# A change to a kernel

A Trainium2 kernel in Tile. Each change is traced through the code before it is run; then its result is given, and at the end why.

## The inputs

From the reference program:

~~~python
D_MODEL = 2048
BATCH = 1
SEQ = 256
DEPTH = 1
N_MIXERS = 4
MEM_LEN = 256
RMS_EPS = 1e-6
NEG = -1e30
BIG = 1e30
SSD_EXPAND = 2
SSD_D_INNER = SSD_EXPAND * D_MODEL
SSD_HEAD_DIM = 64
SSD_N_HEADS = SSD_D_INNER // SSD_HEAD_DIM
SSD_N_GROUPS = 8
SSD_HPG = SSD_N_HEADS // SSD_N_GROUPS
SSD_D_STATE = 128
SSD_CONV = 4
SSD_CHUNK = 128
SSD_CONV_DIM = SSD_D_INNER + 2 * SSD_N_GROUPS * SSD_D_STATE
SSD_IN_DIM = SSD_D_INNER + SSD_CONV_DIM + SSD_N_HEADS
NSA_HEAD_DIM = 128
NSA_N_HEADS = D_MODEL // NSA_HEAD_DIM
NSA_KV_GROUPS = 4
NSA_HPG = NSA_N_HEADS // NSA_KV_GROUPS
NSA_KV_DIM = NSA_KV_GROUPS * NSA_HEAD_DIM
NSA_CMP_BLOCK = 32
NSA_CMP_STRIDE = 16
NSA_CMP_HIDDEN = 256
NSA_SLC_BLOCK = 64
NSA_TOPK = 16
NSA_N_LOCAL = 2
NSA_WINDOW = 512
NSA_Q_BLOCK = 64
NSA_WIN_Q_BLOCK = 128
NSA_IN_DIM = NSA_N_HEADS * NSA_HEAD_DIM + 6 * NSA_KV_DIM + 3 * NSA_N_HEADS
SGU_CHUNK = 128
SGU_WIDTH = 2 * D_MODEL
SGU_GROUPS = 8
SGU_GROUP_DIM = SGU_WIDTH // SGU_GROUPS
XA_HEADS = 4
def setup_inputs(seed=0):
    out = dict(first_inputs(seed))
    for name, value in second_inputs(seed + 1).items():
        if name != "x":
            out[name + "_2"] = value
    return out
def setup_inputs(seed=0):
    import zlib
    import numpy as np
    out = dict(_drawn_inputs(seed))
    spreads = {}
    factors = {'ffn_conv_b': 3.42,
     'kv_norm_g_2': 8.0,
     'fgate_b_2': 64.0,
     'norm1_g_2': 5.354,
     'norm2_g_2': 8.0,
     'conv_b_2': 8.0,
     'final_g_2': 7.958}
    for name, (base, spread) in spreads.items():
        noise = np.random.default_rng([zlib.crc32(name.encode()), seed]).standard_normal(out[name].shape)
        drawn = base * np.exp(spread * noise) if base else spread * noise
        out[name] = __import__('jax').numpy.asarray(drawn.astype(out[name].dtype))
    for name, factor in factors.items():
        out[name] = (out[name] * factor).astype(out[name].dtype)
    return out
~~~

## The kernel

This version passes the check below. Parts that the changes do not touch are left out, as marked.

~~~python
import math
from contextlib import ExitStack
import concourse.bass as bass
import concourse.tile as tile
from concourse import mybir
from concourse._compat import with_exitstack
F32 = mybir.dt.float32
F32R = mybir.dt.float32r
I32 = mybir.dt.int32
AF = mybir.ActivationFunctionType
ALU = mybir.AluOpType
AX = mybir.AxisListType
PSUM = bass.MemoryType.PSUM
P = 128
T = 256
D = 2048
KD = D // P
SLAB = 1024
BPS = SLAB // P
KCM = 8
EPS = 1e-6
NEG = -1e30
SSD_INNER = 4096
SSD_G = 8
SSD_H = 64
SSD_DIN = SSD_INNER + 2 * 1024
FFN_H = 5632
NF = FFN_H // P
N_BUCKETS = 32
MAX_DISTANCE = 128
def _cols(c0, n=P):
    return [(c0, n, 0)]
def outer(kt, n):
    return [(k, j) for k in range(kt) for j in range(n)]
def staggered(ks, n, tail=4):
    head, last = ks[: len(ks) - tail], ks[len(ks) - tail :]
    return [(k, j) for k in head for j in range(n)] + [(k, j) for j in range(n) for k in last]
OUT = (range(0, 5), range(5, 11), range(11, 16))
MIX_ORDER = [8, 9, 10, 11] + list(range(8)) + [12, 13, 14, 15]
def make_plan():
    plan = []
    def add(name, src, chunks, order):
        plan.append((name, src, chunks, order))
    def add_out(pre, src, ks, tail):
        for i, r in enumerate(OUT):
            add(f"{pre}{i}", src, [_cols(c * P) for c in r], staggered(ks, len(r), tail))
    B0, C0, X0 = SSD_INNER + 4096, SSD_INNER + 5120, SSD_INNER
    dt_cols = [(SSD_INNER + SSD_DIN, SSD_H, 0)]
    add("s0", "ssd_w_in", [dt_cols, _cols(B0), _cols(C0), _cols(X0)], outer(KD, 4))
    for g in range(SSD_G):
        for j in range(0 if g else 1, 4):
            add(f"xs{g}_{j}", "ssd_w_in", [_cols(X0 + (4 * g + j) * P)], outer(KD, 1))
        if g:
            add(f"B{g}", "ssd_w_in", [_cols(B0 + g * P)], outer(KD, 1))
            add(f"C{g}", "ssd_w_in", [_cols(C0 + g * P)], outer(KD, 1))
        for j in range(4):
            add(f"z{g}_{j}", "ssd_w_in", [_cols((4 * g + j) * P)], outer(KD, 1))
    add_out("so", "ssd_w_out", list(range(32)), 4)
    add("xk", "xa_w_kv", [_cols(h * P) for h in range(4)], outer(KD, 4))
    add("xq", "xa_w_q", [_cols(h * P) for h in range(4)], outer(KD, 4))
    for i, r in enumerate(((0, 1), (2, 3))):
        add(f"xv{i}", "xa_w_kv", [_cols(512 + c * P) for c in r], outer(KD, 2))
    add_out("xo", "xa_w_o", list(range(4)), 0)
    def ffn(pre, up, down):
        add(f"{pre}up0", up, [_cols(0), _cols(FFN_H), _cols(P), _cols(FFN_H + P)], outer(KD, 4))
        for c in range(2, NF):
            add(f"{pre}g{c}", up, [_cols(c * P)], outer(KD, 1))
            add(f"{pre}v{c}", up, [_cols(FFN_H + c * P)], outer(KD, 1))
        add_out(f"{pre}dn", down, list(range(NF)), 4)
    ffn("f", "ffn_w_up", "ffn_w_down")
    aq, akv, aiq = 0, 1024, 1280
    aik = 2304
    aiw, bq, bk, bv, bf = aik + 64, aik + 80, aik + 80 + 1024, aik + 80 + 2048, aik + 80 + 3072
    misc = [(aik, 64, 0), (aiw, 16, 64), (bf, 8, 96)]
    add("kv", "w_in_2", [_cols(akv), _cols(akv + P), misc, _cols(bk)], outer(KD, 4))
    for c in range(2):
        add(f"bv{c}", "w_in_2", [_cols(bv + (4 * c + j) * P) for j in range(4)], outer(KD, 4))
    for c in range(8):
        add(f"iq{c}", "w_in_2", [_cols(aiq + c * P)], outer(KD, 1))
    for h in range(8):
        add(f"uk{h}", "w_uk", [_cols(h * P)], outer(2, 1))
    for c in range(2):
        add(f"uv{c}", "w_uv", [_cols((4 * c + j) * P) for j in range(4)], outer(2, 4))
    for i in MIX_ORDER:
        if i >= 8:
            if i > 8:
                add(f"bk{i - 8}", "w_in_2", [_cols(bk + (i - 8) * P)], outer(KD, 1))
            add(f"bq{i - 8}", "w_in_2", [_cols(bq + (i - 8) * P)], outer(KD, 1))
        else:
            add(f"aq{i}", "w_in_2", [_cols(aq + i * P)], outer(KD, 1))
    add_out("wo", "w_o_2", MIX_ORDER, 4)
    ffn("s", "w_up_2", "w_down_2")
    return plan
PLAN = make_plan()
NBLK = sum(len(g[3]) for g in PLAN)
NSLAB = -(-NBLK // BPS)
PCOLS = {}
_n = 0
for _name, _w in (
    [(k, KD) for k in ("gpre0", "gpre1", "gpre2", "gpost0", "gpost1", "gpost2", "gmem",
                       "n1", "n2", "fin")]
    + [("scw", 4 * 48), ("scb", 48), ("sD", 32), ("sng", 32),
       ("fcw", 3 * 88), ("fcb", 88), ("gcw", 3 * 88), ("gcb", 88), ("kvg", 2), ("fgb", 8)]
):
    PCOLS[_name] = (_n, _w)
    _n += _w
NPAR = _n
@with_exitstack
def net(ctx: ExitStack, tc: tile.TileContext, A: dict, out: bass.AP, out_tm: bass.AP):
    nc = tc.nc
    V, S, G, TE = nc.vector, nc.scalar, nc.gpsimd, nc.tensor
    per = ctx.enter_context(tc.tile_pool(name="per", bufs=1, side="left"))
    dram = ctx.enter_context(tc.tile_pool(name="dram", bufs=1, space=bass.MemoryType.DRAM))
    top = ctx.enter_context(tc.tile_pool(name="top", bufs=1, side="right"))
    top.tile([P, 8], F32, tag="top", name="top")
    psum = ctx.enter_context(tc.tile_pool(name="psum", bufs=1, space=PSUM))
    banks = {}
    def psum_banks(acc):
        banks.update(acc=list(range(acc)), sm=list(range(acc, 8)))
    def bank(kind):
        b = banks[kind].pop(0)
        banks[kind].append(b)
        return psum.tile([P, 512], F32, tag=f"b{b}", name=kind, bufs=1)
    def acc_ps():
        return bank("acc")
    def sm_ps():
        return bank("sm")
    psum_banks(5)
    cst = per.tile([P, 4, P], F32, tag="cst", name="cst")
    par = per.tile([P, NPAR], F32, tag="par", name="par")
    ident, upper, later, causal = (cst[:, i, :] for i in range(4))
    ones = per.tile([P, P], F32, tag="ones", name="ones")
    def pc(name, i, rows=slice(0, P)):
        c0, w = PCOLS[name]
        assert i < w
        return par[rows, c0 + i : c0 + i + 1]
    raws, slabs = [], []
    LOADS, splits = 4, [4]
    ahead = {}
    pos = [0]
    gi = [0]
    def next_block(n=1):
        b = pos[0]
        pos[0] += n
        s, o = divmod(b, BPS)
        assert o + n <= BPS
        while len(raws) <= min(s + LOADS, NSLAB - 1):
            i = len(raws)
            raws.append(per.tile([P, SLAB], F32, tag="raw", name=f"raw{i}", bufs=5))
            if i in ahead:
                ahead[i]()
            step = SLAB // 2 if i == 0 else SLAB
            for c in range(0, SLAB, step):
                nc.sync.dma_start(raws[i][:, c : c + step], A["w"][i][:, c : c + step])
        while len(slabs) <= min(s + splits[0], NSLAB - 1):
            i = len(slabs)
            sp = per.tile([P, 2, SLAB], F32R, tag="split", name=f"sp{i}", bufs=5)
            step = SLAB // 2 if i == 0 else SLAB
            for c in range(0, SLAB, step):
                sl = slice(c, c + step)
                S.activation(sp[:, 0, sl], raws[i][:, sl], AF.Copy)
                V.tensor_tensor(sp[:, 1, sl], raws[i][:, sl], sp[:, 0, sl], op=ALU.subtract)
            slabs.append(sp)
            if i == 0:
                per.tile([P, 8], F32, tag="pad", name="pad")
        sp = slabs[s]
        return sp[:, 0, o * P : (o + n) * P], sp[:, 1, o * P : (o + n) * P]
    waiting = []
    def after(n, fn):
        waiting.append((pos[0] + n, fn))
    def due():
        while any(w[0] <= pos[0] for w in waiting):
            waiting.pop(min(range(len(waiting)), key=lambda i: waiting[i][0]))[1]()
    def take(name):
        g = PLAN[gi[0]]
        assert g[0] == name, (g[0], name)
        gi[0] += 1
        return len(g[2]), g[3]
    def proj(name, act, evac, mid=None, each=None, wide=True, early=0, delay=0):
        n, order = take(name)
        ps, left = {}, {}
        for k, j in order:
            left[j] = left.get(j, 0) + 1
        last = {j: left[j] for j in left}
        done, seen = [], set()
        rows = list(dict.fromkeys(k for k, _ in order))
        for k, j in order:
            i = rows.index(k)
            for r in rows[i : i + 1 + early] if early else ():
                act(r)
            hi, lo = next_block()
            a = act(k)
            if each is not None and k not in seen:
                each(k)
            seen.add(k)
            if j not in ps:
                ps[j] = acc_ps()
            first = left[j] == last[j]
            left[j] -= 1
            if wide:
                TE.matmul(ps[j], hi, a.rearrange("p a t -> p (a t)"), start=first, stop=False)
            else:
                for c in range(2):
                    TE.matmul(ps[j][:, :T], hi, a[:, c], start=first and c == 0, stop=False)
            TE.matmul(ps[j][:, :T], lo, a[:, 0], start=False, stop=left[j] == 0)
            due()
            if left[j] == 0:
                if mid is None:
                    evac(j, ps[j])
                else:
                    done.append(j)
        if mid is not None:
            finish = mid()
            def rest():
                finish()
                for j in done:
                    evac(j, ps[j])
            if delay:
                after(delay, rest)
            else:
                rest()
    def total(ps, rows=None, dst=None):
        b = per.tile([P, T], F32, tag="tb", name="tb", bufs=3)
        S.activation(b, ps[:, T:], AF.Copy)
        if dst is None:
            dst = per.tile([P, T], F32, tag="ts", name="ts", bufs=3)
        V.tensor_tensor(dst, ps[:, :T], b, op=ALU.add)
        if rows is not None:
            V.tensor_tensor(dst, dst, rows, op=ALU.mult)
        return dst
    def times(ps, rows):
        dst = per.tile([P, T], F32, tag="ts", name="ts", bufs=3)
        V.tensor_tensor(dst, ps[:, :T], rows, op=ALU.mult)
        return dst
    def proj_tm(name, act, evac):
        n, order = take(name)
        kt = order[-1][0] + 1
        ps = [acc_ps(), acc_ps()]
        for k in range(kt):
            hi, lo = next_block(n)
            a = act(k)
            for t in range(2):
                sl = slice(t * P, (t + 1) * P)
                TE.matmul(ps[t][:, : n * P], a[:, 0, sl], hi, start=k == 0, stop=False)
                TE.matmul(ps[t][:, : n * P], a[:, 0, sl], lo, start=False, stop=False)
                TE.matmul(ps[t][:, : n * P], a[:, 1, sl], hi, start=False, stop=k == kt - 1)
            due()
        for t in range(2):
            evac(t, ps[t][:, : n * P])
    def keep_warm(n, lhs, rhs):
        p = sm_ps()
        for _ in range(n):
            TE.matmul(p[:, : rhs.shape[-1]], lhs, rhs, start=True, stop=True)
    def row(name, bufs=3):
        return per.tile([P, T], F32, tag="row", name=name, bufs=bufs)
    def rstd_ps(sq, dim, eps, name, warm=(0, 0)):
        ps = sm_ps()
        for i, q in enumerate(sq):
            for t in range(2):
                TE.matmul(ps[:, t : t + 1], q[:, t * P : (t + 1) * P], ones[:, 0:1],
                          start=i == 0 and t == 0, stop=i == len(sq) - 1 and t == 1)
        if warm[0]:
            keep_warm(warm[0], ones, sq[-1][:, :P])
        def c2(n):
            return per.tile([P, 2], F32, tag=n, name=f"{name}_{n}", bufs=2)
        v, hv, y, t = c2("r_v"), c2("r_hv"), c2("r_y"), c2("r_t")
        V.tensor_scalar(v, ps[:, 0:2], 1.0 / dim, eps, op0=ALU.mult, op1=ALU.add)
        V.tensor_scalar(y.bitcast(I32), v.bitcast(I32), -0.5, float(0x5F3759DF),
                        op0=ALU.mult, op1=ALU.add)
        V.tensor_scalar(hv, v, -0.5, None, op0=ALU.mult)
        for _ in range(3):
            for i in range(2):
                c = slice(i, i + 1)
                V.scalar_tensor_tensor(t[:, c], y[:, c], hv[:, c], y[:, c],
                                       op0=ALU.mult, op1=ALU.mult)
            V.scalar_tensor_tensor(y, t, 1.5, y, op0=ALU.add, op1=ALU.mult)
        p2 = sm_ps()
        for i in range(2):
            TE.transpose(p2[:, i * P : (i + 1) * P], y[:, i : i + 1].broadcast_to([P, P]), ident)
        if warm[1]:
            keep_warm(warm[1], y[:, 0:1].broadcast_to([P, P]), ones)
        return y, p2[:, :T]
    def rstd(sq, dim, eps, name):
        y, ps = rstd_ps(sq, dim, eps, name)
        return y, to_row(ps, name)
    def to_row(ps, name):
        r = row(f"{name}_row")
        S.activation(r, ps, AF.Copy)
        return r
    def split(dst, src, gain=None):
        if gain is None:
            S.activation(dst[:, 0], src, AF.Copy)
            V.tensor_tensor(dst[:, 1], src, dst[:, 0], op=ALU.subtract)
        else:
            S.activation(dst[:, 0], src, AF.Copy, scale=gain)
            V.scalar_tensor_tensor(dst[:, 1], src, gain, dst[:, 0], op0=ALU.mult, op1=ALU.subtract)
    def htile(name):
        return per.tile([P, 2, T], F32R, tag="h", name=name, bufs=16)
    def fly(name):
        return per.tile([P, 2, T], F32R, tag="fly", name=name, bufs=6)
    class Squares:
        def __init__(self, name, n, alone=2):
            self.n, self.alone, self.i = n, alone, 0
            self.acc = [per.tile([P, T], F32, tag="sqa", name=f"{name}{c}", bufs=3)
                        for c in range(2)]
            self.tiles = list(self.acc) if n > 2 else []
        def add(self, src):
            i = self.i
            self.i += 1
            if i < 2 and self.n > 2:
                S.activation(self.acc[i], src, AF.Square)
                return
            q = per.tile([P, T], F32, tag="sq", name="sq", bufs=3)
            S.activation(q, src, AF.Square)
            if i >= self.n - self.alone:
                self.tiles.append(q)
            else:
                a = self.acc[i % 2]
                V.tensor_tensor(a, a, q, op=ALU.add)
        def rstd(self, *args):
            return rstd(self.sums(), *args)
        def sums(self):
            assert self.i == self.n
            return self.tiles
    def parts(tiles):
        return lambda k: tiles[k]
    def onfly(src, gain=None):
        have = {}
        def act(k):
            if k not in have:
                have[k] = fly(f"fly{k}")
                split(have[k], src(k), None if gain is None else gain(k))
            return have[k]
        return act
    yg_stack, ssd_stack = ExitStack(), ExitStack()
    sp = ssd_stack.enter_context(
        tc.tile_pool(name="ssd", bufs=1, side="left", reuse_waits="tile"))
    dta = sp.tile([P, 2, SSD_H], F32, tag="dta", name="dta")
    xin_stack = ExitStack()
    xin = xin_stack.enter_context(tc.tile_pool(name="xin", bufs=1, side="right"))
    x0 = [xin.tile([P, 2, T], F32, tag=f"x{i}", name=f"x{i}") for i in range(8)]
    assert PCOLS["gpre0"][0] == 0
    nc.sync.dma_start(par[:, :KD], A["par"][:, :KD])
    for i in range(8):
        ahead[i] = lambda i=i: nc.sync.dma_start(x0[i], A["x"][:, 2 * i : 2 * i + 2, :])
    V.memset(ones, 1.0)
    keep_warm(12, ones, ones)
    warm = per.tile([P, 1], F32, tag="warm", name="warm")
    S.activation(warm, ones[:, :1], AF.Tanh)
    ahead[8] = lambda: nc.sync.dma_start(cst, A["cst"])
    ahead[9] = lambda: nc.sync.dma_start(par[:, KD:], A["par"][:, KD:])
    ahead[10] = lambda: nc.sync.dma_start(dta, A["dta"])
    xh, st, s0 = [], {}, {}
    def x_part(k):
        if k == len(xh):
            xh.append(htile(f"xh{k}"))
            split(xh[k], x0[k // 2][:, k % 2, :], pc("gpre0", k))
        return xh[k]
    def x_norm():
        s = Squares("x0", KD)
        for k in range(KD):
            s.add(x0[k // 2][:, k % 2, :])
        def finish():
            st["col"], st["row"] = s.rstd(D, EPS, "x0")
        return finish
    proj("s0", x_part, lambda j, ps: s0.update({j: ps}), mid=x_norm, wide=False)
    xin_stack.close()
    c0, _ = PCOLS["scw"]
    half = per.tile([P, 32], F32, tag="half", name="half")
    V.memset(half, 0.5)
    G.tensor_tensor(par[:, c0 : c0 + 240], par[:, c0 : c0 + 240], half[:, :1].broadcast_to([P, 240]),
                    op=ALU.mult)
    def conv4_silu(dst, ps, c, narrow=True):
        u = (times if narrow else total)(ps, xrow)
        a = sp.tile([P, T], F32, tag="cv", name="cv", bufs=3)
        S.activation(a, u, AF.Identity, scale=pc("scw", 3 * 48 + c), bias=pc("scb", c))
        for sh in (1, 2, 3):
            V.scalar_tensor_tensor(a[:, sh:], u[:, : T - sh], pc("scw", (3 - sh) * 48 + c),
                                   a[:, sh:], op0=ALU.mult, op1=ALU.add)
        th = sp.tile([P, T], F32, tag="th", name="th", bufs=2)
        S.activation(th, a, AF.Tanh)
        V.scalar_tensor_tensor(dst, th, 1.0, a, op0=ALU.add, op1=ALU.mult)
    def z_gate(dst, ps):
        u = total(ps, xrow)
        th = sp.tile([P, T], F32, tag="th", name="thz", bufs=2)
        S.activation(th, u, AF.Tanh, scale=0.5)
        V.scalar_tensor_tensor(dst, th, 1.0, u, op0=ALU.add, op1=ALU.mult)
    def softplus(dst, x, tmp, sign):
        ab, e, r, s2, q = tmp
        V.tensor_scalar(ab, x, -1.0, None, op0=ALU.mult)
        V.tensor_tensor(ab, ab, x, op=ALU.min)
        S.activation(e, ab, AF.Exp)
        V.tensor_scalar(r, e, 2.0, None, op0=ALU.add)
        V.reciprocal(r, r)
        V.tensor_tensor(r, r, e, op=ALU.mult)
        V.tensor_tensor(s2, r, r, op=ALU.mult)
        V.tensor_scalar(q, s2, 2.0 / 17, None, op0=ALU.mult)
        for n in (15, 13, 11, 9, 7, 5, 3):
            V.scalar_tensor_tensor(q, q, 2.0 / n, s2, op0=ALU.add, op1=ALU.mult)
        V.scalar_tensor_tensor(q, q, 2.0, r, op0=ALU.add, op1=ALU.mult)
        V.tensor_scalar(ab, x, sign, 0.0, op0=ALU.mult, op1=ALU.max)
        V.tensor_tensor(dst, ab, q, op=ALU.add)
    dtm = sp.tile([P, 2, SSD_H], F32, tag="dtm", name="dtm")
    acs = sp.tile([P, 2, SSD_H], F32, tag="acs", name="acs")
    dte = sp.tile([P, SSD_H], F32, tag="dte", name="dte")
    csd = dram.tile([SSD_H, T], F32, name="csd")
    def steps(raw):
        n = SSD_H
        w = sp.tile([P, 8, 2, n], F32, tag="R", name="w", bufs=3)
        y = w[:, 5]
        p = sm_ps()
        for c in range(2):
            TE.transpose(p[:, c * n : (c + 1) * n], raw[:, c * P : (c + 1) * P], ident[:n, :n])
        for c in range(2):
            V.scalar_tensor_tensor(y[:, c], p[:, c * n : (c + 1) * n], st["col"][:, c : c + 1],
                                   dta[:, 0], op0=ALU.mult, op1=ALU.add)
        softplus(dtm, y, [w[:, c] for c in range(5)], 1.0)
        S.activation(dta[:, 1], dta[:, 1], AF.Exp)
        atm = sp.tile([P, 2, n], F32, tag="atm", name="atm")
        V.scalar_tensor_tensor(atm, dtm, -1.0, dta[:, 1].unsqueeze(1).broadcast_to([P, 2, n]),
                               op0=ALU.mult, op1=ALU.mult)
        return atm
    def decays(atm):
        n = SSD_H
        cs = sp.tile([n, T], F32, tag="R", name="cs", bufs=3)
        p = sm_ps()
        for c in range(2):
            TE.matmul(p[:n, c * P : (c + 1) * P], atm[:, c, :], upper, start=True, stop=True)
        V.tensor_copy(cs, p[:n, :T])
        nc.sync.dma_start(csd, cs)
        p = sm_ps()
        for c in range(2):
            TE.matmul(p[:, c * n : (c + 1) * n], upper, atm[:, c, :], start=True, stop=True)
        TE.matmul(p[:, 2 * n : 3 * n], later, atm[:, 0, :], start=True, stop=True)
        V.tensor_copy(acs.rearrange("p c h -> p (c h)"), p[:, : 2 * n])
        S.activation(dte, p[:, 2 * n : 3 * n], AF.Exp)
    def group_tiles(g):
        return (sp.tile([P, T], F32, tag="Bm", name=f"Bm{g}", bufs=2),
                sp.tile([P, T], F32, tag="Cm", name=f"Cm{g}", bufs=2),
                sp.tile([P, 4, T], F32, tag="xs", name=f"xs{g}", bufs=2))
    xrow = sp.tile([P, T], F32, tag="xrow", name="xrow")
    V.tensor_copy(xrow, st["row"])
    tiles0 = Bm, Cm, xs = group_tiles(0)
    dt_raw = sp.tile([SSD_H, T], F32, tag="dtr", name="dtr")
    S.activation(dt_raw, s0[0][:SSD_H, :T], AF.Copy)
    conv4_silu(Bm, s0[1], 32)
    conv4_silu(Cm, s0[2], 40)
    conv4_silu(xs[:, 0, :], s0[3], 0)
    atm = steps(dt_raw)
    for j in range(1, 4):
        proj(f"xs0_{j}", parts(xh), lambda _, ps: conv4_silu(xs[:, j, :], ps, j), wide=False)
    splits[0] = 1
    ygp = yg_stack.enter_context(
        tc.tile_pool(name="ygp", bufs=1, side="right", reuse_waits="tile"))
    yg = [ygp.tile([P, 4, T], F32, tag=f"yg{g}", name=f"yg{g}") for g in range(SSD_G)]
    ysq = Squares("ysq", 32)
    def scored(Bm, Cm):
        p = sm_ps()
        TE.matmul(p[:, :T], Bm[:, :P], Cm, start=True, stop=True)
        TE.matmul(p[:, T : 3 * P], Bm[:, P:], Cm[:, P:], start=True, stop=True)
        return p
    def scores_in(p):
        cb = sp.tile([P, 3, P], F32, tag="cb", name="cb", bufs=2)
        S.activation(cb[:, 1, :], p[:, P:T], AF.Copy)
        for c in (0, 2):
            V.tensor_tensor(cb[:, c, :], p[:, c * P : (c + 1) * P], upper, op=ALU.mult)
        return cb
    def masks(g, cb, M):
        def rows(c):
            m = sp.tile([P, 8, P], F32, tag="R", name=f"R{g}_{c}", bufs=3)
            src = csd[8 * g : 8 * g + 8, c * P : (c + 1) * P]
            nc.sync.dma_start(m, bass.AP(tensor=src.tensor, offset=src.offset,
                                         ap=[[0, P], [T, 8], [1, P]]))
            return m
        def within(c, m):
            for h in range(8):
                V.tensor_scalar(m[:, h, :], m[:, h, :], acs[:, c, 8 * g + h : 8 * g + h + 1], 0.0,
                                op0=ALU.subtract, op1=ALU.min)
            S.activation(m, m, AF.Exp)
            V.tensor_tensor(m, m, cb[:, 2 * c, :].unsqueeze(1).broadcast_to([P, 8, P]),
                            op=ALU.mult)
            return m
        def between():
            m = rows(1)
            e = sp.tile([P, 8, P], F32, tag="R", name=f"E{g}", bufs=3)
            S.activation(e, m, AF.Exp)
            V.tensor_tensor(e, e, cb[:, 1, :].unsqueeze(1).broadcast_to([P, 8, P]), op=ALU.mult)
            M.append(e)
            after(16, lambda: M.append(within(1, m)))
        M.append(within(0, rows(0)))
        after(16, between)
    def turned_xs(xs):
        ps = []
        for c in range(2):
            p = sm_ps()
            for j in range(4):
                TE.transpose(p[:, j * P : (j + 1) * P], xs[:, j, c * P : (c + 1) * P], ident)
            ps.append(p)
        return ps
    def steps_in(g, ps):
        xdt = []
        for c, p in enumerate(ps):
            xd = sp.tile([P, 8, 64], F32, tag="xdt", name="xdt", bufs=3)
# ... lines 504 to 507 left out
        xde = sp.tile([P, 8, 64], F32, tag="xde", name="xde", bufs=1)
# ... lines 509 to 525 left out
    def gated(g, xs, ps):
        for i, p in enumerate(ps):
            for j in (2 * i, 2 * i + 1):
                t = sp.tile([P, T], F32, tag="cv", name="yx", bufs=3)
                V.scalar_tensor_tensor(t, xs[:, j, :], pc("sD", 4 * g + j),
                                       p[:, (j % 2) * T : (j % 2 + 1) * T],
                                       op0=ALU.mult, op1=ALU.add)
                V.tensor_tensor(yg[g][:, j, :], t, yg[g][:, j, :], op=ALU.mult)
                ysq.add(yg[g][:, j, :])
    held = []
    def cluster(g, Bm, Cm, xs):
        back = held.pop() if held else None
        ps = results(*back) if back else None
        sc = scored(Bm, Cm)
        tx = turned_xs(xs)
        if back:
            gated(back[0], back[1], ps)
        xd = steps_in(g, tx)
        cb, M = scores_in(sc), []
        held.append((g, xs, M, xd))
        after(14, lambda: masks(g, cb, M))
    def last():
        g, xs, M, xd = held.pop()
        gated(g, xs, results(g, xs, M, xd))
# ... lines 550 to 570 left out
    xp = ctx.enter_context(tc.tile_pool(name="xp", bufs=1, side="left", reuse_waits="tile"))
    X = [xp.tile([P, 4, T], F32, tag=f"X{i}", name=f"X{i}") for i in range(4)]
    def m4tile(name):
        return xp.tile([P, 4, T], F32, tag="m", name=name, bufs=4)
    def of4(tiles, k):
        return tiles[k // 4][:, k % 4, :]
# ... lines 577 to 581 left out
    _, yrow = ysq.rstd(SSD_INNER, 4 * EPS, "yn")
    mh, mst = [], {}
    msq = Squares("msq", KD, 0)
    def memory(k):
        h = htile(f"mh{k}")
        split(h, of4(memr, k), pc("gmem", k))
        mh.append(h)
        msq.add(of4(memr, k))
        if k == KD - 1:
            mst["col"], mst["row"] = msq.rstd(D, EPS, "mem")
# ... lines 592 to 594 left out
        def gain():
            while gained:
                dst, t, g = gained.pop(0)
                S.activation(dst, t, AF.Copy, scale=g)
        for i, r in enumerate(OUT):
            def ev(j, ps):
                k = r[j]
                if k // 4 not in m:
                    m[k // 4] = m4tile(f"{pre}m{k}")
                t = total(ps, rows) if wide else ps[:, :T]
                s.add(t)
                gained.append((of4(m, k), t, pc(gpost, k)))
                if i < 2:
                    gain()
# ... lines 609 to 614 left out
                def each(k):
                    t, left = divmod(k - 8, 3) if i == 0 else divmod(k - 2, 3)
                    if left == 0 and 0 <= t < (8 if i == 0 else KD - 8):
                        side(t + (0 if i == 0 else 8))
            proj(f"{pre}{i}", act(), ev, each=each, wide=wide, early=2)
        return m, s, gain
    def residual(m, s, gain, gpre, name, tile_of, warm=(0, 0)):
        _, r_ps = rstd_ps(s.sums(), D, EPS, name + "r", warm)
        gain()
        hs, r_sb = [], []
        def upto(k):
            while len(hs) <= k:
                a = len(hs)
                b = a + (1 if a < 2 else 2)
                x, mm = (t[a // 4][:, a % 4 : a % 4 + b - a, :] for t in (X, m))
# ... lines 630 to 634 left out
                for i in range(a, b):
                    h = tile_of(f"{name}{i}")
                    split(h, of4(X, i), pc(gpre, i))
                    hs.append(h)
            return hs[k]
        return upto
    def x_stats(name, st):
        def mid():
            s = Squares(f"{name}sq", KD, 0)
            for k in range(KD):
                s.add(of4(X, k))
            def finish():
                st["col"], st["row"] = s.rstd(D, EPS, name)
            return finish
        return mid
# ... lines 650 to 653 left out
    ap = xa_stack.enter_context(
        tc.tile_pool(name="xa", bufs=1, side="right", reuse_waits="tile"))
    hs = residual(m, osq, gain, "gpre1", "ha",
                  lambda n: ap.tile([P, 2, T], F32R, tag="ha", name=n, bufs=16))
# ... lines 658 to 665 left out
    def scores(h):
# ... lines 667 to 670 left out
        mx = ap.tile([P, 2], F32, tag="mx", name="mx", bufs=2)
        V.tensor_reduce(out=mx, in_=p.rearrange("p (t m) -> p t m", t=2), axis=AX.X, op=ALU.max)
        V.tensor_scalar(mx, mx, -scale, None, op0=ALU.mult)
        e = ap.tile([P, 2, T], F32, tag="e", name="e", bufs=2)
        sm = ap.tile([P, 2], F32, tag="smm", name="smm", bufs=2)
# ... lines 676 to 682 left out
    def transposed(h, e):
        p = sm_ps()
        for mt in range(2):
            for t in range(2):
                TE.transpose(p[:, mt * T + t * P : mt * T + (t + 1) * P],
                             e[:, t, mt * P : (mt + 1) * P], ident)
        pt = ap.tile([P, 2, T], F32, tag="pt", name="pt", bufs=4)
        S.activation(pt.rearrange("p a b -> p (a b)"), p, AF.Copy)
        pts[h] = pt
    def ev(j, ps):
        qx[j] = total(ps, st["row"], ap.tile([P, T], F32, tag="q", name=f"q{j}", bufs=4))
        after(4 + 8 * j, lambda: scores(j))
    proj("xq", hs, ev, mid=x_stats("xa", st), early=2, delay=8)
    def attended(heads):
        ps = {}
        for h in heads:
            ps[h] = sm_ps()
            for mt in range(2):
                TE.matmul(ps[h][:, :T], vt[:, mt, h * P : (h + 1) * P], pts[h][:, mt, :],
                          start=mt == 0, stop=mt == 1)
        for h in heads:
            oh[h] = fly(f"xo{h}")
            split(oh[h], ps[h][:, :T])
    for i in range(2):
        proj_tm(f"xv{i}", parts(mh),
                lambda t, ps: S.activation(vt[:, t, i * T : (i + 1) * T], ps, AF.Copy,
                                           scale=mst["col"][:, t : t + 1]))
# ... lines 710 to 712 left out
    def ffn(pre, hs, cw, cb, side=None):
        stack = ExitStack()
        hp = stack.enter_context(
            tc.tile_pool(name=pre + "hp", bufs=1, side="right", reuse_waits="tile"))
        hid = {}
        st = {}
        gate = {}
        def conv3(ps, c):
            u = total(ps, st["row"])
            a = hp.tile([P, T], F32, tag="a", name="a", bufs=3)
            S.activation(a, u, AF.Identity, scale=pc(cw, 2 * 88 + c), bias=pc(cb, c))
            for sh in (1, 2):
                V.scalar_tensor_tensor(a[:, sh:], u[:, : T - sh], pc(cw, (2 - sh) * 88 + c),
                                       a[:, sh:], op0=ALU.mult, op1=ALU.add)
            return a
        def ev_gate(c, ps):
            a = conv3(ps, c)
            gate[c] = hp.tile([P, T], F32, tag="gt", name="gt", bufs=2)
            S.activation(gate[c], a, AF.Silu)
        def ev_val(c, ps):
            a = conv3(ps, NF + c)
            hid[c] = hp.tile([P, T], F32, tag=f"hid{c}", name=f"hid{c}")
            V.tensor_tensor(hid[c], gate[c], a, op=ALU.mult)
        proj(f"{pre}up0", hs, lambda j, ps: (ev_val if j % 2 else ev_gate)(j // 2, ps),
             mid=x_stats(pre, st), early=2, delay=8)
        if side is not None:
            side()
        for c in range(2, NF):
            proj(f"{pre}g{c}", hs, lambda _, ps: ev_gate(c, ps))
            proj(f"{pre}v{c}", hs, lambda _, ps: ev_val(c, ps))
        return stack, hid
    bd2 = dram.tile([8, P, 384], F32, name="bd2")
    def position_bias():
        t5 = fly("t5").bitcast(F32).rearrange("p a t -> p (a t)")
        G.dma_start(t5[:N_BUCKETS, :392], A["t5"])
        p = sm_ps()
        TE.matmul(p[:8, :384], t5[:N_BUCKETS, 384:392], t5[:N_BUCKETS, :384], start=True, stop=True)
        bvec = fly("bvec").bitcast(F32).rearrange("p a t -> p (a t)")[:8, :384]
        S.activation(bvec, p[:8, :384], AF.Copy)
        bd = dram.tile([8, 384], F32, name="bd")
        G.dma_start(bd, bvec)
        G.dma_start(bd2, bass.AP(tensor=bd.tensor, offset=bd[0:1].offset,
                                 ap=[[384, 8], [0, P], [1, 384]]))
# ... lines 756 to 762 left out
    mp = mx_stack.enter_context(
        tc.tile_pool(name="mix", bufs=1, side="right", reuse_waits="tile"))
    st = {}
    cm = mp.tile([P, 384], F32, tag="cm", name="cm")
# ... lines 767 to 769 left out
    HALF = ((0, P), (P, 384))
    cd = dram.tile([8, T], F32, name="cd")
    cum = mp.tile([P, 2, 8], F32, tag="cum", name="cum")
    kidx = mp.tile([P, T], F32, tag="kidx", name="kidx")
    wtm = mp.tile([P, 2, P], F32, tag="wtm", name="wtm")
    sel = mp.tile([P, 384], F32, tag="sel", name="sel")
    V.tensor_copy(sel, cm)
    def idx_scores(i, ps):
        q = total(ps, st["row"])
        def scores():
            for hh in range(2):
                h = 2 * i + hh
                r = slice(hh * 64, hh * 64 + 64)
                p = sm_ps()
                TE.matmul(p[:, :P], q[r, :P], kidx[r, :P], start=True, stop=True)
                TE.matmul(p[:, P:384], q[r, P:], kidx[r, :], start=True, stop=True)
                rl = mp.tile([P, 384], F32, tag="rl", name="rl", bufs=2)
                S.activation(rl, p[:, :384], AF.Relu, scale=0.125)
                for t, (a, b) in enumerate(HALF):
                    V.scalar_tensor_tensor(sel[:, a:b], rl[:, a:b], wtm[:, t, 64 + h : 65 + h],
                                           sel[:, a:b], op0=ALU.mult, op1=ALU.add)
        after(8, scores)
    craw, ckv, kbs = {}, {}, {}
    def latents(j, ps):
        if j < 2:
            craw[j] = total(ps, st["row"],
                            mp.tile([P, 384], F32, tag="lg", name="craw", bufs=2)[:, :T])
        else:
# ... lines 798 to 801 left out
            for k in range(2):
                V.scalar_tensor_tensor(craw[k], craw[k], pc("kvg", k), crow,
                                       op0=ALU.mult, op1=ALU.mult)
                ckv[k] = fly(f"ckv{k}")
                split(ckv[k], craw[k])
    def misc(ms):
        V.tensor_copy(kidx[:64], ms[:64])
# ... lines 809 to 814 left out
        y = mp.tile([P, 2, 8], F32, tag="fy", name="fy")
        c0, _ = PCOLS["fgb"]
        V.tensor_tensor(y, wtm[:, :, 96:104],
                        par[:, c0 : c0 + 8].unsqueeze(1).broadcast_to([P, 2, 8]), op=ALU.add)
        lf = mp.tile([P, 2, 8], F32, tag="lf", name="lf")
        tmp = mp.tile([P, 5, 2, 8], F32, tag="lgt", name="lgt")
        softplus(lf, y, [tmp[:, c] for c in range(5)], -1.0)
        V.tensor_scalar(lf, lf, -1.0, None, op0=ALU.mult)
        def sums():
# ... lines 824 to 832 left out
            cums = mp.tile([8, T], F32, tag="rl", name="cums", bufs=2)
# ... lines 834 to 836 left out
    def ev(j, ps):
        if j < 2:
            latents(j, ps)
        elif j == 2:
            craw[2] = total(ps, st["row"], mp.tile([P, T], F32, tag="rl", name="ms", bufs=2))
        else:
            kbs[0] = total(ps, st["row"], mp.tile([P, T], F32, tag="kb", name="kb", bufs=2))
            misc(craw[2])
            latents(2, None)
    proj("kv", hs, ev, mid=x_stats("mx", st), early=2, delay=8)
    tbias = []
    for i in range(4):
        tbias.append(per.tile([P, 2, T], F32, tag="fly", name=f"tbias{i}", bufs=6))
# ... lines 850 to 852 left out
    vb = mp.tile([P, 2, 1024], F32, tag="vb", name="vb")
    for c in range(2):
        proj_tm(f"bv{c}", hs,
                lambda t, ps: S.activation(vb[:, t, c * 512 : (c + 1) * 512], ps, AF.Copy,
                                           scale=st["col"][:, t : t + 1]))
    for c in range(8):
        proj(f"iq{c}", hs, lambda _, ps: idx_scores(c, ps))
    m8 = mp.tile([P, 2, 8], F32, tag="m8", name="m8")
    def select():
        for t, (a, b) in enumerate(HALF):
            V.max(out=m8[:, t, :], in_=sel[:, a:b])
            V.match_replace(out=sel[:, a:b], in_to_replace=m8[:, t, :], in_values=sel[:, a:b],
                            imm_value=-3e38)
    def selected():
        V.tensor_scalar(sel, sel, -2e38, NEG, op0=ALU.is_gt, op1=ALU.mult)
        V.tensor_tensor(sel, sel, cm, op=ALU.add)
# ... lines 869 to 871 left out
    ka = mp.tile([P, 8, T], F32, tag="ka", name="ka")
    va = mp.tile([P, 2, 1024], F32, tag="va", name="va")
    for h in range(8):
        proj(f"uk{h}", parts(ckv), lambda _, ps: total(ps, None, ka[:, h, :]))
    for c in range(2):
        proj_tm(f"uv{c}", parts(ckv),
                lambda t, ps: S.activation(va[:, t, c * 512 : (c + 1) * 512], ps, AF.Copy))
    mix = {}
    def attend(i, ps, k, v, bias, op):
        q = total(ps, st["row"])
        after(6, lambda: cluster((i, q, k, v, bias, op)))
    weighed, turned_w = [], []
    def cluster(head=None):
# ... lines 885 to 899 left out
        if w is not None:
            pt = mp.tile([P, 384], F32, tag="ptx", name="ptx", bufs=2)
# ... lines 902 to 907 left out
        if head is not None:
            l = mp.tile([P, 384], F32, tag="lg", name="lg", bufs=2)
            V.scalar_tensor_tensor(l, ps[:, :384], scale, bias, op0=ALU.mult, op1=op)
            mx = mp.tile([P, 2], F32, tag="mxx", name="mxx", bufs=2)
            sm = mp.tile([P, 2], F32, tag="smx", name="smx", bufs=2)
# ... lines 913 to 925 left out
    for i in MIX_ORDER:
        h = i % 8
        vs = slice(h * P, (h + 1) * P)
        bias = mp.tile([P, 384], F32, tag="bias", name="bias", bufs=3)
        if i >= 8:
            cb = mp.tile([P, T], F32, tag="cumb", name="cumb", bufs=2)
# ... lines 932 to 936 left out
            if h:
                kb = mp.tile([P, T], F32, tag="kb", name="kb", bufs=2)
# ... lines 939 to 951 left out
    for i, r in enumerate(OUT):
        def ev(j, ps):
            k = r[j]
            V.tensor_tensor(of4(X, k), of4(X, k), total(ps), op=ALU.add)
            h = htile(f"h2_{k}")
            split(h, of4(X, k), pc("n2", k))
            hs.append(h)
        if i == 1:
# ... lines 960 to 965 left out
    def scaled():
        for k in unscaled:
            if k // 4 not in o:
                o[k // 4] = m4tile(f"o{k // 4}")
            S.activation(of4(o, k), of4(X, k), AF.Copy, scale=pc("fin", k))
        unscaled.clear()
    for i, r in enumerate(OUT):
        def ev(j, ps):
            k = r[j]
            V.tensor_tensor(of4(X, k), of4(X, k), total(ps), op=ALU.add)
            s.add(of4(X, k))
            unscaled.append(k)
            if i < 2:
                scaled()
# ... lines 980 to 997 left out
    fstack.close()
    assert gi[0] == len(PLAN)
def _pack_weights(np, src):
    w = np.zeros((NSLAB, P, SLAB), np.float32)
    b = 0
    for _, name, chunks, order in PLAN:
        m = src[name]
        for k, j in order:
            s, o = divmod(b, BPS)
            for c0, n, d0 in chunks[j]:
                w[s, :, o * P + d0 : o * P + d0 + n] = m[k * P : (k + 1) * P, c0 : c0 + n]
            b += 1
    return w
def _cm(np, v):
    v = np.asarray(v)
    return v.reshape(-1, v.shape[-1] // P, P).transpose(2, 0, 1).reshape(P, -1)
def _bucket(np):
    n = np.arange(256)
    exact = N_BUCKETS // 2
    nf = np.maximum(n, 1).astype(np.float32)
    large = exact + (np.log(nf / exact) / math.log(MAX_DISTANCE / exact)
                     * (N_BUCKETS - exact)).astype(np.int32)
    return np.where(n < exact, n, np.minimum(large, N_BUCKETS - 1))
# ... lines 1021 to 1055 left out
    def tok(a):
        return np.ascontiguousarray(a[0].T.reshape(KD, P, T).transpose(1, 0, 2))
# ... lines 1058 to 1066 left out
def _result(np, r):
    o = np.asarray(r["out"]).transpose(1, 0, 2).reshape(KCM * P, T).T
    return np.concatenate([o, np.asarray(r["out_tm"]).reshape(T, -1)], 1)
def kernel(**inputs):
# ... lines 1071 to 1075 left out
    aps = {
        k: nc.dram_tensor(k, v.shape, mybir.dt.from_np(v.dtype), kind="ExternalInput").ap()
        for k, v in arrays.items()
    }
    out = nc.dram_tensor("out", (P, KCM, T), F32, kind="ExternalOutput").ap()
    out_tm = nc.dram_tensor("out_tm", (2, P, D - KCM * P), F32, kind="ExternalOutput").ap()
# ... lines 1082 to 1086 left out
~~~

## The check

Each version is built for the chip and then run in the instruction-level simulator with its race detector on. The run must end, and the outputs must be finite and agree with the reference within bounds. A version can fail by a data race, a semaphore race, a deadlock, NaN or inf, wrong values, a read of memory that it has not written, or a refusal by the build. The simulator fills memory that was never written with NaN and refuses most reads of bytes that still belong to an earlier tile. Tile gives a tile its slot at its first write; tiles of one tag take their slots in the order in which the code first writes them, while other ready work may be reordered; a deadlock over slots is found when the kernel is built.

## Change 1, to the kernel above

~~~diff
--- before.py
+++ after.py
@@ -92,6 +92,7 @@
     ffn("s", "w_up_2", "w_down_2")
     return plan
 PLAN = make_plan()
+TOKEN_MAJOR = ("xv", "bv", "uv", "sdn")
 NBLK = sum(len(g[3]) for g in PLAN)
 NSLAB = -(-NBLK // BPS)
 PCOLS = {}
@@ -135,6 +136,9 @@
         assert i < w
         return par[rows, c0 + i : c0 + i + 1]
     raws, slabs = [], []
+    mine = [g[0].startswith(TOKEN_MAJOR) for g in PLAN for _ in g[3]]
+    moving = [2 * sum(mine[i : i + BPS]) > len(mine[i : i + BPS])
+              for i in range(0, len(mine), BPS)]
     LOADS, splits = 4, [4]
     ahead = {}
     pos = [0]
@@ -154,7 +158,9 @@
                 nc.sync.dma_start(raws[i][:, c : c + step], A["w"][i][:, c : c + step])
         while len(slabs) <= min(s + splits[0], NSLAB - 1):
             i = len(slabs)
-            sp = per.tile([P, 2, SLAB], F32R, tag="split", name=f"sp{i}", bufs=5)
+            off = 8 if moving[i] else 0
+            sp = per.tile([P, 2 * SLAB + 16], F32R, tag="split", name=f"sp{i}", bufs=5)
+            sp = sp[:, off : off + 2 * SLAB].rearrange("p (a n) -> p a n", a=2)
             step = SLAB // 2 if i == 0 else SLAB
             for c in range(0, SLAB, step):
                 sl = slice(c, c + step)
@@ -262,7 +268,7 @@
         if warm[0]:
             keep_warm(warm[0], ones, sq[-1][:, :P])
         def c2(n):
-            return per.tile([P, 2], F32, tag=n, name=f"{name}_{n}", bufs=2)
+            return per.tile([P, 2], F32, tag=n, name=f"{name}_{n}", bufs=1 + (n == "r_y"))
         v, hv, y, t = c2("r_v"), c2("r_hv"), c2("r_y"), c2("r_t")
         V.tensor_scalar(v, ps[:, 0:2], 1.0 / dim, eps, op0=ALU.mult, op1=ALU.add)
         V.tensor_scalar(y.bitcast(I32), v.bitcast(I32), -0.5, float(0x5F3759DF),
~~~

### Trace

1. Hunks in order.
 - `TOKEN_MAJOR`: a module tuple of name prefixes.
 - `mine`, `moving`: Python lists over `PLAN`, one flag per block and one flag per slab.
 - `next_block`: tag "split" grows from [P, 2, 1024] to [P, 2064] F32R, 5 slots, with `sp` rebound to a 2048-element window starting at 0 or 8.
 - `c2`: tags "r_v", "r_hv", "r_t" drop from 2 slots to 1; "r_y" stays at 2.

2. Lists. `g[0].startswith(TOKEN_MAJOR)` takes a tuple, which is legal. `for _ in g[3]` makes one entry per block, so `len(mine)` is NBLK. Stepping by BPS = 8 gives ceil(NBLK/8) = NSLAB entries. The loop bound `min(s + splits[0], NSLAB - 1)` keeps `moving[i]` in range. The values choose only an offset, so a misclassified slab cannot change arithmetic. A trip through i = 0: blocks 0..7 belong to "s0", giving False and off = 0.

3. Window. Does off = 8 run past the row? 8 + 2048 = 2056 ≤ 2064, so no. `rearrange("p (a n) -> p a n", a=2)` over a unit-step slice gives steps 1024 and 1, both along the partition. Half 1 then starts at element 1024 + off, and ends at 2056 at most. Dim 0 keeps the tile's row step of 2064, as the Trainium skill requires of an operand's partitions.

4. Who writes before reading? `S.activation(sp[:, 0, sl], ...)` and `V.tensor_tensor(sp[:, 1, sl], ...)` use the rebound `sp`. For i = 0 there are two trips of 512; otherwise there is one of 1024. Both halves are wholly written. `slabs.append(sp)` stores the same view, and `return sp[:, 0, o * P : (o + n) * P]` reads at most up to 1024 of a half. The 16 spare elements have no reader.

5. Does alternation of offsets in one slot leave old bytes readable? Slot reuse is by whole tile: sp5 takes its slot only once sp0's accessors are done. The windows lie inside the tile, and every byte in a window is written anew. Tile tracks the accesses through the tile under the AP, as it already does for sliced and rearranged views such as `fly("t5").bitcast(F32).rearrange(...)`.

6. Operand legality. Offset 8 × 4 B = 32 B is a multiple of the element size, which is the alignment rule in the Trainium skill. Dtype remains F32R for both matmul roles, with unit steps and the same 128 to 512 column widths. PSUM banks and start flags are untouched.

7. Single-slot r tiles. Is any value needed after the next call's first write? `v` is read by the `y` and `hv` instructions; `hv` and `t` are read only in the three Newton rounds. Only `y` escapes (`return y, p2[:, :T]`, kept in the printed lines as `st["col"]` or `mst["col"]`), and it keeps 2 slots. The transposes and `keep_warm` read `y` as well, never the reduced tags.

8. Deadlock over those slots? Take two calls. The second `v` write waits for the first call's `y` and `hv` instructions; the second `hv` and `t` wait for the first Newton rounds. Those depend on the first call's `ps`, and on nothing the second call produces. First writes follow code order, and the readers named come before the second call's first writes, so the waits run backwards only. No cycle arises; at most VectorE waits briefly.

9. Space. "split" adds 5 × 64 = 320 B. With 32 B padding the r tags give back 3 × 32 = 96 B, net +224 B. Visible peak in `ffn`, for `per`: cst 2048, par 4736 (1178 columns), ones 512, raw 20480, split 41280, pad 32, tb/ts/row 9216, r tags 160, h 32768, fly 12288, sqa/sq 6144, warm 32, half 128 = 129824. X and m add 32768. `hp` adds a 3072, gt 2048, hid 45056 = 50176. top adds 32. The sum is 212800 against about 208 KiB, leaving a very thin margin. Tiles in the omitted lines (980 to 997 and `residual` among them) could consume that, so the sum is a lower bound.

10. Other phases. The visible `mix` tiles come to 48320, for 129824 + 32768 + 48320 + 32 = 210944, also under the limit, with partly hidden lines. The `ssd` and `xa` totals are not formed here.

11. Weighing. Addressing, initialisation, legality and slot order close from printed lines. The riskiest new access is the matmul read of half 1 at off = 8, closed by 2056 ≤ 2064 and the full write of `sp[:, 1, sl]`. The residual danger is a build refusal for space, with only a very thin margin visibly left; the trimmed r tags return part of the growth and the visible sum fits. The forecast is a pass.

Verdict before the run: it passes the check (chance of passing: 83 in 100).

### Result

The version passed the check.

## Why change 1 passed

A near version deadlocked:

~~~text
DeadlockException: Deadlock detected!
Tile har_r_y_7567 (needed by I-7570, InstTensorScalarPtr from kernel.py::274) is waiting for a slot of tag 'r_y' of pool 'per' (bufs=1); all of that tag's slots are held by mem_r_y_6756.
Tile xkt_7589 (needed by I-7819, InstTensorTensor from kernel.py::233) is waiting for a slot of tag 'm' of pool 'xp' (bufs=4); all of that tag's slots are held by som0_6166, som12_7492, som4_6241, som8_6937.
Tile tb_7835 (needed by I-7836, InstActivation from kernel.py::230) is waiting for a slot of tag 'tb' (without tag= or offset=, a tile's tag is its name) of pool 'per' (bufs=3); all of that tag's slots are held by tb_7817, tb_7823, tb_7829.
[cut]
~~~

From that version to this one:

~~~diff
--- before.py
+++ after.py
@@ -269,5 +269,5 @@
             keep_warm(warm[0], ones, sq[-1][:, :P])
         def c2(n):
-            return per.tile([P, 2], F32, tag=n, name=f"{name}_{n}", bufs=1)
+            return per.tile([P, 2], F32, tag=n, name=f"{name}_{n}", bufs=1 + (n == "r_y"))
         v, hv, y, t = c2("r_v"), c2("r_hv"), c2("r_y"), c2("r_t")
         V.tensor_scalar(v, ps[:, 0:2], 1.0 / dim, eps, op0=ALU.mult, op1=ALU.add)
~~~

Change 1 cuts the four `c2` tags to one slot, all except "r_y", which `bufs=1 + (n == "r_y")` leaves at two. That exception carries the version. `rstd_ps` returns `y`, and `memory` stores it in `mst["col"]`. Its readers, `scale=mst["col"][:, t : t + 1]`, sit in the `xv` projections, which `PLAN` places after `xq`. `xq` multiplies by `hs`, built by `residual(m, osq, gain, "gpre1", "ha", ...)`, whose `rstd_ps` call (name + "r") first writes a fresh `y`.

With one slot, that write waits for the memory column, whose last readers are issued later, behind work needing the write. The message says this: `har_r_y_7567` waits for 'r_y' (bufs=1), held by `mem_r_y_6756`. The waits on 'm' and 'tb' are likely stalls behind it. With two slots, the later `y` tiles use the second while the memory column keeps the first.

The other three tags are safe at one: `v`, `hv` and `t` have no reader after the Newton rounds. The rule, from the message and code: a slot frees only after its tile's last access, here the last read. The moved "split" window stays inside its tile: 8 + 2048 = 2056 of 2064 elements.

The trace in hindsight. Step 7 decided it: `y` alone escapes, in the printed lines as `st["col"]` or `mst["col"]`, and keeps two slots. It did not walk the case that needs the second one, where the memory column is still live when the "ha" residual writes its own `y`; step 8 covered the reduced tags only. The sums in steps 9 and 10 recount to 212800 and 210944 B, but rest on left-out lines. The pass settles that doubt, and the ones about the `ssd` and `xa` totals, for the build: the tiles fitted. A chip run is not run.

To carry over. When a change cuts a tag to one slot, list which tiles leave the function that makes them, and check that each one's last reader does not depend on the first write of a later tile of that tag.
